# A change to a kernel

A Trainium2 kernel in Tile. Each change is traced through the code before it is run; then its result is given, and at the end why.

## The inputs

From the reference program:

~~~python
D_MODEL = 1024
BATCH = 1
SEQ = 1024
DEPTH = 1
D_CONV = D_MODEL // 2
D_POOL = D_MODEL // 2
D_SC = D_MODEL // 2
CONV_A_K = 31
SC_K = 3
POOL_WINDOWS = (2, 4, 8, 16)
N_POOL_GROUPS = len(POOL_WINDOWS)
POOL_GROUP_DIM = D_POOL // N_POOL_GROUPS
POOL_OUT_DIM = D_MODEL // N_POOL_GROUPS
MAX_WINDOW = max(POOL_WINDOWS)
N_BRANCH = 3
PROJ_SPLITS = (D_CONV, 2 * D_CONV, 2 * D_CONV + D_POOL, 2 * D_CONV + D_POOL + D_SC,
               2 * D_CONV + D_POOL + 2 * D_SC, 2 * D_CONV + D_POOL + 3 * D_SC)
D_IN_PROJ = 2 * D_CONV + D_POOL + 3 * D_SC + N_BRANCH * D_MODEL
N_MEM = 256
XATTN_HEADS = 4
XATTN_HEAD_DIM = D_MODEL // XATTN_HEADS
MOE_GROUPS = 4
EXPERTS_PER_GROUP = 4
N_EXPERTS = MOE_GROUPS * EXPERTS_PER_GROUP
EXPERT_TOP_K = 2
D_EXPERT = D_MODEL // 4
EPS = 1e-6
kernel_name = "hybrid_gated_conv_pool_shortconv_hiermoe"
~~~

The reference program's inputs, by name, type and shape:

~~~text
x: float32 [1, 1024, 1024]
mem: float32 [1, 256, 1024]
norm_mix_g: float32 [1, 1024]
w_in: float32 [1, 1024, 6144]
conv_a_w: float32 [1, 31, 512]
conv_a_b: float32 [1, 512]
ln_a_g: float32 [1, 512]
ln_a_b: float32 [1, 512]
w_a_out: float32 [1, 512, 1024]
w_pool_grp: float32 [1, 4, 128, 256]
pool_scale: float32 [1, 1024]
conv_c_w: float32 [1, 3, 512]
w_c_out: float32 [1, 512, 1024]
w_o: float32 [1, 1024, 1024]
norm_x_g: float32 [1, 1024]
norm_mem_g: float32 [1, 1024]
w_xq: float32 [1, 1024, 1024]
w_xkv: float32 [1, 1024, 2048]
w_xo: float32 [1, 1024, 1024]
norm_ffn_g: float32 [1, 1024]
w_rg: float32 [1, 1024, 4]
b_rg: float32 [1, 4]
w_re: float32 [1, 1024, 16]
b_re: float32 [1, 16]
w_e_gate: float32 [1, 16, 1024, 256]
w_e_up: float32 [1, 16, 1024, 256]
w_e_down: float32 [1, 16, 256, 1024]
norm_f_g: float32 [1024]
~~~

## The kernel

This version passes the check below. Parts that the changes do not touch are left out, as marked.

~~~python
from contextlib import ExitStack
import concourse.bass as bass
import concourse.tile as tile
from concourse import mybir
from concourse.bass import ds
from concourse.masks import make_identity
from concourse._compat import with_exitstack
F32 = mybir.dt.float32
F32R = mybir.dt.float32r
BF16 = mybir.dt.bfloat16
I32 = mybir.dt.int32
AF = mybir.ActivationFunctionType
OP = mybir.AluOpType
# ... lines 14 to 16 left out
P = 128
H = P // 2
D = 1024
S = 1024
KD = D // P
NT = S // P
NMEM = 256
NH = 4
NE = 16
# ... lines 26 to 28 left out
EPS = 1e-6
BIG = 1e30
NBLK = S // P
ORDER = [0, 4, 8, 12, 1, 5, 9, 13, 2, 6, 10, 14, 3, 7, 11, 15]
NF = 13
NB_MORE = NF * (NBLK - 2) + (NE - NF) * NBLK
# ... lines 35 to 41 left out
class Split:
    def __init__(self, hi, lo):
        self.hi = hi
        self.lo = lo
    def __getitem__(self, i):
        return Split(self.hi[i], self.lo[i])
def mm3(nc, outs, lhs, rhs, first, last):
    for o, r in zip(outs, rhs):
        nc.tensor.matmul(o, lhsT=lhs.hi, rhs=r.hi, start=first, stop=False)
    for o, r in zip(outs, rhs):
        nc.tensor.matmul(o, lhsT=lhs.hi, rhs=r.lo, start=False, stop=False)
    for o, r in zip(outs, rhs):
        nc.tensor.matmul(o, lhsT=lhs.lo, rhs=r.hi, start=False, stop=last)
class Stream:
# ... lines 56 to 67 left out
    def load_to(self, n):
        n = min(n, len(self.items))
        while self.n_dma < n:
            i = self.n_dma
            src = self.items[i][0]
# ... lines 73 to 76 left out
            r = r[:, :src.shape[1]]
            self.queue.dma_start(r, src)
            self.raw[i] = r
            self.n_dma += 1
    def split_to(self, n):
# ... lines 82 to 84 left out
        while self.n_split < n:
            i = self.n_split
            pool, th, tl, nb = self.rings_of(i)
            hi = pool.tile([P, D], F32R, tag=th, bufs=nb, name=f"wh{i}")
            lo = pool.tile([P, D], F32R, tag=tl, bufs=nb, name=f"wl{i}")
            raw = self.raw.pop(i)
            w = raw.shape[1]
            hi = hi[:, :w]
            lo = lo[:, :w]
            g = self.items[i][1]
            if g is None:
                e_hi, e_lo = self.units_of(i)
                if e_hi is nc.scalar:
                    e_hi.copy(hi, raw)
                else:
                    e_hi.tensor_copy(hi, raw)
                e_lo.tensor_tensor(lo, raw, hi.bitcast(F32), op=OP.subtract)
            else:
                nc.scalar.activation(hi, raw, AF.Copy, scale=g)
                nc.vector.scalar_tensor_tensor(lo, raw, g, hi.bitcast(F32), op0=OP.mult, op1=OP.subtract)
            self.got[i] = Split(hi, lo)
# ... lines 106 to 110 left out
def kernel_body(ctx: ExitStack, tc: tile.TileContext, x, mem, rows, cols, w_in, w_ac,
# ... lines 112 to 114 left out
    pe, act, dve, pool_e = nc.tensor, nc.scalar, nc.vector, nc.gpsimd
    dram = ctx.enter_context(tc.tile_pool(name="dram", bufs=1, space=DRAM))
    kv_d = dram.tile([4, P, D], F32, name="kv_d")
    x1_d = dram.tile([S, D], F32, name="x1_d")
    t_d = dram.tile([S + P, D], F32, name="t_d")
    x2_d = dram.tile([S + 4 * P, D], F32, name="x2_d")
# ... lines 121 to 125 left out
    sm = psums.enter_context(tc.tile_pool(name="sm", bufs=2, space=PSUM))
    small = ctx.enter_context(tc.tile_pool(name="small", bufs=2))
# ... lines 128 to 137 left out
    ident2 = colt[:, 0:H]
# ... lines 139 to 141 left out
    def rstd_of(ss, name, n=1, y=None, base=EPS):
        pool = small if y is None else mo
        v = pool.tile([P, NT], F32, tag="v", bufs=2, name=f"v_{name}")[:, :n]
        if y is None:
            y = pool.tile([P, NT], F32, tag="y", bufs=2, name=f"y_{name}")[:, :n]
        pool_e.tensor_scalar(v, ss, 1.0 / D, base, op0=OP.mult, op1=OP.add)
        pool_e.tensor_tensor(y, v, minus_half[:, :n], op=OP.pow)
        return y
    def sumsq(src, junk, name):
        ss = small.tile([P, 1], F32, tag="ss", name=f"ss_{name}")
        act.activation(junk, src, AF.Square, accum_out=ss)
        return ss
    def transposes(src, name, n=8):
        ps = acc_tile(f"tr_{name}")
        for k in range(n):
            pe.transpose(ps[:, k * P:(k + 1) * P], src[:, k * P:(k + 1) * P], ident)
        return ps
    def split_into(dst, src):
        act.copy(dst.hi, src)
        dve.tensor_tensor(dst.lo, src, dst.hi.bitcast(F32), op=OP.subtract)
# ... lines 162 to 167 left out
    hT = Split(hpool.tile([P, KD, S], F32R, name="hTh"), hpool.tile([P, KD, S], F32R, name="hTl"))
# ... lines 169 to 174 left out
    def load_rows(key, src, queue):
        t = pp.tile([P, D], F32, tag="xr", bufs=5, name=f"xr_{key}")
        xr[key] = t
        queue.dma_start(t, src)
# ... lines 179 to 189 left out
    dve.memset(epst, EPS)
# ... lines 191 to 200 left out
    def prep_square(key, b, i, n):
        if i == 0:
            sums[b] = small.tile([P, n], F32, tag="ssb", name=f"ssb{b}")
        act.activation(junk, xr[key], AF.Square, accum_out=sums[b][:, i:i + 1])
    def prep_rstd(b, n):
        rstds[b] = rstd_of(sums[b], b, n)
# ... lines 207 to 219 left out
    for h in range(2):
        src = {4 * h + k: mps[h][:, k * NMEM:(k + 1) * NMEM] for k in range(4)}
        for k in src:
            act.activation(memT.hi[:, k, :], src[k], AF.Copy, scale=col("gm", k))
        if h == 0:
            st.split_to(1)
        for k in src:
            dve.scalar_tensor_tensor(memT.lo[:, k, :], src[k], col("gm", k), memT.hi[:, k, :].bitcast(F32),
                                     op0=OP.mult, op1=OP.subtract)
# ... lines 229 to 234 left out
    nc.sync.dma_start(g_mix, rows[0:1, :].to_broadcast([P, D]))
# ... lines 236 to 241 left out
        ps = sm.tile([P, 512], F32, tag="sm", name="rbm_ps")
# ... lines 243 to 296 left out
    for c in range(16):
# ... lines 298 to 304 left out
        if c == 0:
            for k in range(KD):
                pe.matmul(o, lhsT=w.hi[:, k * P:(k + 1) * P], rhs=memT.hi[:, k, :], start=k == 0, stop=False)
                pe.matmul(o, lhsT=w.hi[:, k * P:(k + 1) * P], rhs=memT.lo[:, k, :], start=False, stop=False)
            for k in range(KD):
                pe.matmul(o, lhsT=w.lo[:, k * P:(k + 1) * P], rhs=memT.hi[:, k, :], start=False, stop=k == KD - 1)
# ... lines 311 to 320 left out
        if c % 4 == 3:
            ev = pp.tile([P, D], F32, tag="ev", bufs=2, name=f"kvev{c}")
            dve.tensor_tensor(ev.rearrange("p (c m) -> p c m", c=4), ps.rearrange("p (c m) -> p c m", c=4),
                              rbm[:, None, :].to_broadcast([P, 4, NMEM]), op=OP.mult)
# ... lines 325 to 342 left out
    def fill(n):
        for _ in range(n):
            if fillers:
                fillers.pop(0)()
    conv = [ap_.tile([P, S], F32, name=f"conv{i}") for i in range(4)]
    def queue_conv(i, glu):
        def tap0():
            dve.tensor_scalar(conv[i], glu[:, 0:S], col("conv_w", i * TAPS), col("conv_b", i),
                              op0=OP.mult, op1=OP.add)
        fillers.append(tap0)
        for k in range(1, TAPS):
            fillers.append(lambda k=k: dve.scalar_tensor_tensor(
                conv[i], glu[:, k:k + S], col("conv_w", i * TAPS + k), conv[i], op0=OP.mult, op1=OP.add))
# ... lines 356 to 378 left out
    def stage_a(i):
        proj(("in", T_AG + i), ev_sig(("a", i)), 5)
        def ev(ps):
            glu = ap_.tile([P, PADA + S], F32, tag="glu", bufs=2, name=f"glu{i}")
            pool_e.memset(glu[:, 0:PADA], 0.0)
            dve.tensor_tensor(glu[:, PADA:PADA + S], ps, sig.pop(("a", i)), op=OP.mult)
            queue_conv(i, glu)
        proj(("in", T_AV + i), ev, 5)
    def stage_p(g):
        w = 2 << g
        bh = mp.tile([P, S], F32R, tag="bh", bufs=4, name=f"ph{g}")
        bl = mp.tile([P, S], F32R, tag="bl", bufs=4, name=f"pl{g}")
        pooled = Split(bh, bl)
        def ev_u(ps):
            u = tmp_tile(f"u{g}", D + PADP)
            pool_e.memset(u[:, 0:PADP], 0.0)
            act.copy(u[:, PADP:], ps)
            s = u
            lo = 0
            sh = 1
            while sh < w:
                nx = tmp_tile(f"s{g}_{sh}", D + PADP)
                dve.tensor_tensor(nx[:, lo + sh:], s[:, lo + sh:], s[:, lo:D + PADP - sh], op=OP.add)
                lo += sh
# ... lines 403 to 405 left out
            dve.scalar_tensor_tensor(r, s[:, PADP:], 1.0 / w, u[:, PADP:], op0=OP.mult, op1=OP.subtract)
            c0 = CW["cinv"] + g * 16
            dve.tensor_tensor(r[:, 0:16], s[:, PADP:PADP + 16], colt[:, c0:c0 + 16], op=OP.mult)
            dve.tensor_tensor(r[:, 0:16], r[:, 0:16], u[:, PADP:PADP + 16], op=OP.subtract)
# ... lines 410 to 425 left out
    def stage_c1(i):
        loc = {}
        def ev_x(ps):
            t = tmp_tile(f"cx{i}")
            act.copy(t, ps)
            loc["x"] = t
        def ev_c(ps):
            p = tmp_tile(f"cp{i}", 2 + S)
            pool_e.memset(p[:, 0:2], 0.0)
            dve.tensor_tensor(p[:, 2:2 + S], ps, loc["x"], op=OP.mult)
            c = tmp_tile(f"cc{i}")
            dve.tensor_scalar(c, p[:, 0:S], col("conv_c", 3 * i), None, op0=OP.mult)
            for k in (1, 2):
                dve.scalar_tensor_tensor(c, p[:, k:k + S], col("conv_c", 3 * i + k), c, op0=OP.mult, op1=OP.add)
            loc["c"] = c
        def ev_b(ps):
            c = loc["c"]
            dve.tensor_tensor(c, ps, c, op=OP.mult)
            b = Split(mp.tile([P, S], F32R, tag="bh", bufs=4, name=f"cbh{i}"),
                      mp.tile([P, S], F32R, tag="bl", bufs=4, name=f"cbl{i}"))
# ... lines 446 to 450 left out
    def stage_out(br, tg, j, bvec):
        proj(("in", tg + j), ev_sig((br, j)), 4)
        def mm():
            w = mst.get(W_ITEM[("out", br, j // 2)])
            ps = acc_tile(f"pso{br}_{j}")
# ... lines 456 to 459 left out
        def mm_halves():
            w = mst.get(W_ITEM[("out", br, j // 2)])
            pss = []
            for c0 in (0, 512):
                ps = sm.tile([P, 512], F32, tag="sm", name=f"pso{br}_{j}_{c0}")
# ... lines 465 to 485 left out
    def ln_queue():
# ... lines 487 to 499 left out
        def f_cen(i, h):
            sl = conv[i][:, h * 512:(h + 1) * 512]
            dve.tensor_tensor(sl, sl, loc["mean", h], op=OP.subtract)
        def f_sq(i):
            q = tmp_tile(f"lnsq{i}")
            act.activation(q, conv[i], AF.Square)
# ... lines 506 to 516 left out
        def f_newton(h):
# ... lines 518 to 522 left out
            for _ in range(2):
                dve.scalar_tensor_tensor(q, var, EPS, y, op0=OP.add, op1=OP.mult)
# ... lines 525 to 562 left out
    def split_s():
        fill(len(fillers))
        for i in range(4):
            b = Split(mp.tile([P, S], F32R, tag="bh", bufs=4, name=f"sh{i}"),
                      mp.tile([P, S], F32R, tag="bl", bufs=4, name=f"sl{i}"))
# ... lines 568 to 572 left out
    for n, (wi, mm, ev, nf) in enumerate(steps):
# ... lines 574 to 583 left out
        if n == 2:
            for dst in (t_d, out):
                nc.sync.dma_start(dst[S:S + P, :], zeros)
            for g in range(4):
                x2_rows.append(nc.sync.dma_start(x2_d[S + g * P:S + (g + 1) * P, :], zeros))
# ... lines 589 to 591 left out
        ps = mm()
# ... lines 593 to 595 left out
    rp = ctx.enter_context(tc.tile_pool(name="rp", bufs=1, reuse_waits="tile"))
# ... lines 597 to 600 left out
    pool_e.memset(atp.tile([P, 32], F32, name="shift"), 0.0)
# ... lines 602 to 619 left out
    def raw_of_ring(i):
# ... lines 621 to 623 left out
        return (ringp, "raw2", 4) if q < 7 else (mo, "raw3", N_RAW3)
# ... lines 625 to 659 left out
    cnti = rp.tile([P, NE + 4], I32, name="cnti")
    cntf = rp.tile([P, NE + 4], F32, name="cntf")
    res = {}
    def res_load(g, src):
        t = atp.tile([P, D], F32, tag="res", bufs=3, name=f"res{g}")
        nc.sync.dma_start(t, src[(g % NT) * P:(g % NT + 1) * P, :])
        res[g] = t
    def routing_loads():
        nc.sync.dma_start(grow, rows[1:2, :].to_broadcast([P, D]))
        nc.sync.dma_start(w_rt, w_r)
        nc.sync.dma_start(b_rt, b_r.to_broadcast([P, 20]))
        small_int = dict(allow_small_or_imprecise_dtypes=True)
        pool_e.iota(iota256, pattern=[[1, 256]], base=0, channel_multiplier=0, **small_int)
        pool_e.iota(desc, pattern=[[-1, NE]], base=NE, channel_multiplier=0, **small_int)
        pool_e.iota(tokp[:, 0, :], pattern=[[0, NT]], base=0, channel_multiplier=1, **small_int)
        pool_e.iota(tokp[:, 1, :], pattern=[[P, NT]], base=0, channel_multiplier=0, **small_int)
        pool_e.iota(idxf, pattern=[[0, 2], [0, NE]], base=S, channel_multiplier=1, **small_int)
        for k in range(2):
            pool_e.iota(tokr[:, k, :, 1:3], pattern=[[P, NT], [P, 2]], base=-S, channel_multiplier=0, **small_int)
        pool_e.iota(gcol, pattern=[[0, 2], [P, 4], [0, 4]], base=0, channel_multiplier=0, **small_int)
        pool_e.iota(trif, pattern=[[1, P]], base=0, channel_multiplier=-1, **small_int)
    def routing_consts():
# ... lines 682 to 684 left out
        dve.tensor_tensor(ident2, ident[:, 0:H], ident[:, H:P], op=OP.add)
# ... lines 686 to 690 left out
    def act_split(name):
        return Split(atp.tile([P, KD, P], F32R, tag="ah", bufs=2, name=f"ah{name}"),
                     atp.tile([P, KD, P], F32R, tag="al", bufs=2, name=f"al{name}"))
# ... lines 694 to 698 left out
        dve.tensor_tensor(r, ps, r, op=OP.add)
# ... lines 700 to 705 left out
    def w_norm(t):
        x1, xn, ss = live.pop(("x1", t))
        dve.tensor_scalar(xn, x1, rstd_of(ss, f"w{t}"), None, op0=OP.mult)
# ... lines 709 to 711 left out
    def tr_back(key, t):
        ps = transposes(live.pop((key, t)), f"{key}{t}")
        act.copy(slot(t), k8(ps))
    def post_s(ps, t):
# ... lines 716 to 721 left out
        for h in range(NH):
            sl = slice(h * NMEM, (h + 1) * NMEM)
            act.activation(pr[:, sl], ps[:, sl], AF.Exp, scale=sc, bias=mx[:, h:h + 1],
                           accum_out=sums[:, h:h + 1])
        live["e", t] = pr, sums
    def s_norm(t):
        pr, sums = live.pop(("e", t))
        dve.reciprocal(sums, sums)
        for h in range(NH):
            sl = slice(h * NMEM, (h + 1) * NMEM)
            dve.tensor_scalar(pr[:, sl], pr[:, sl], sums[:, h:h + 1], None, op0=OP.mult)
        live["s", t] = pr
    def post_v(ps, t):
        x2, xn, ss = post_norm(ps, 16 + t, x2_d, "v")
        r = rstd_of(ss, f"v{t}")
# ... lines 737 to 749 left out
    def v_tr(t):
        ps = transposes(res[16 + t], f"v{t}")
        tT = row_tile(f"tT{t}")
        act.copy(tT, ps)
# ... lines 754 to 761 left out
    def v_choice(t, pr):
# ... lines 763 to 767 left out
        dve.tensor_tensor(ml, lg[:, t, 4:20].rearrange("p (g e) -> p g e", g=4),
                          gsel[:, :, None].to_broadcast([P, 4, 4]), op=OP.add)
# ... lines 770 to 776 left out
    def v_rank(t):
# ... lines 778 to 784 left out
        for k, s in ((0, s1), (1, s2)):
            dve.scalar_tensor_tensor(junk, s[:, t, :], 1.0, prk[:, 0:NE], op0=OP.mult, op1=OP.mult,
                                     accum_out=r12[:, k, t:t + 1])
# ... lines 788 to 791 left out
        for k, s in ((0, s1), (1, s2)):
            si.append(sml.tile([P, 3, NE], BF16, tag=f"si{k}", name=f"si{k}_{t}"))
            dve.tensor_tensor(si[k], s[:, t:t + 1, :].to_broadcast([P, 3, NE]),
                              tokr[:, k, t, :, None].to_broadcast([P, 3, NE]), op=OP.mult)
# ... lines 796 to 816 left out
        ps = acc_tile(f"{name}{t}")
# ... lines 818 to 831 left out
        ps = gemm("w", t, w, mid)
# ... lines 833 to 842 left out
    for i in range(KD):
        wq = ast.get(I_WQ + i)
        ps = acc_tile(f"A{i}")
# ... lines 846 to 854 left out
        act.activation(a.hi, ps, AF.Copy, scale=col("gx", i))
        dve.scalar_tensor_tensor(a.lo, ps, col("gx", i), a.hi.bitcast(F32), op0=OP.mult, op1=OP.subtract)
# ... lines 857 to 864 left out
        ps = gemm("s", t, wa, mid)
# ... lines 866 to 883 left out
        ps = acc_tile(f"VW{j}")
# ... lines 885 to 907 left out
        ps = gemm("v", t, wv, mid)
# ... lines 909 to 920 left out
    ss = small.tile([P, 1], F32, tag="ss", name="ss_v7a")
    ss2 = small.tile([P, 1], F32, tag="ss", name="ss_v7b")
    ph = [acc_tile(f"v7_{h}")[:, 0:512] for h in range(2)]
    seven = {}
    def cols(h):
        return slice(h * 512, (h + 1) * 512)
    def add_half(h):
        dve.tensor_tensor(x2[:, cols(h)], ph[h], x2[:, cols(h)], op=OP.add)
        act.activation(xn[:, cols(h)], x2[:, cols(h)], AF.Square, accum_out=(ss, ss2)[h])
        (dve if h else pool_e).tensor_tensor(xgr[:, cols(h)], x2[:, cols(h)], grow[:, cols(h)], op=OP.mult)
    def tr_half(h):
# ... lines 932 to 935 left out
        act.copy(tT7[:, cols(h)], seven["tr"][:, cols(h)])
# ... lines 937 to 942 left out
                f()
    ast.load_to(EW + 2 * T7)
    add_half(1)
    x2_rows.append(nc.sync.dma_start(x2_d[T7 * P:, :][0:P, :], x2))
    pool_e.tensor_scalar(ss, ss, 1.0 / D, EPS, op0=OP.mult, op1=OP.add)
    rstd7 = rstd_of(ss2, "v7", base=ss)
    rt7 = sm.tile([P, 512], F32, tag="sm", name="rt7")
    logits(rt7, tT7, range(4))
    tr_half(1)
    v_slots(6)
    act.activation(xn, xgr, AF.Copy, scale=rstd7)
    act.dma_start(t_d[T7 * P:S, :], xn)
    logits(rt7, tT7, range(4, 8))
    live["v", T7] = rstd7
    v_choice(T7, rt7)
    v_rank(7)
    v_slots(7)
    ET = mybir.EngineType
    CALC = [ET.PE, ET.Activation, ET.DVE]
    CALC_P = CALC + [ET.Pool]
    pc = sm.tile([P, 512], F32, tag="sm", name="pc")
    pe.matmul(pc[:, 0:NE], lhsT=ones, rhs=msum, start=True, stop=True)
    SLOTS = {"y": (0, 1, 2)}
    mslots = {"y": 0}
    x_free, x_slot = [3, 4, 5, 6, 7], {}
    def mslot(kind):
        i = SLOTS[kind][mslots[kind] % len(SLOTS[kind])]
        mslots[kind] += 1
        return merged[:, i, :]
    xg = {}
    def tok_of_slot(e, b):
        return toki[:, b, ORDER[e]:ORDER[e] + 1]
    def w_of_slot(e, b):
        return wslot[:, b, ORDER[e]:ORDER[e] + 1]
    wtwice = gs.rearrange("p t g -> p (t g)")[:, 0:NE]
    def w_twice(e):
        return wtwice[:, ORDER[e]:ORDER[e] + 1]
    def count_of(e, engines):
        return nc.values_load(cnti[0:1, ORDER[e]:ORDER[e] + 1], engines=engines, min_val=0, max_val=S)
    def by_rows(e, b, move, n=None):
        idx = tok_of_slot(e, b)
        if b == 0 or n:
            n = n or P
            move(n, idx[0:n])
            return
        with tc.If(count_of(e, [ET.Pool]) > P + H) as cmp:
            move(P, idx)
        with cmp.Else():
            move(H, idx[0:H])
    def gather_rows(dst, src, e, b, n=None):
        by_rows(e, b, n=n, move=lambda n, idx: pool_e.indirect_dma_start(
            out=dst[0:n], out_offset=None, in_=src[:, :], in_offset=bass.IndirectOffsetOnAxis(ap=idx, axis=0)))
    x2_row = idxf.bitcast(I32)
    adds = []
    def in_order(i, g):
        tc.chain_iter_dep(f"x2_{g}", i.ins)
    def after(i, j):
        tc.add_manual_dep(i.ins, j.ins.name, mybir.DependencyInfo(mybir.DependencyClass.Sync, mybir.DependencyReason.DATA),
                          reason="rows of x2")
    def x2_mark():
        i = pool_e.memset(between, 0.0)
        for g in range(4):
            in_order(i, g)
        return i
    def add_rows(ys, e, b, n):
        pool_e.memset(between, 0.0)
        g = ORDER[e] // 4
        i = pool_e.indirect_dma_start(
            out=x2_d[:, :], out_offset=bass.IndirectOffsetOnAxis(ap=x2_row[0:n, b, ORDER[e]:ORDER[e] + 1], axis=0),
            in_=ys[0:n], in_offset=None, compute_op=OP.add)
        for j, gj in adds:
            if gj != g:
                tc.declare_no_dep(i.ins, j.ins, reason="different rows")
        in_order(i, g)
        adds.append((i, g))
    def gather(e, b):
        x_slot[e, b] = x_free.pop(0)
        xg[e, b] = merged[:, x_slot[e, b], :]
        gather_rows(xg[e, b], t_d, e, b)
    def gathered_used(e, b):
# ... lines 1023 to 1030 stand in the diff
            gather(e, 1)
    gather_second(0)
    gather(1, 0)
    gather_second(1)
    def x_tr(src, ps):
        for k in range(KD):
            pe.transpose(ps[k // 4][:, k % 4 * P:(k % 4 + 1) * P], src[:, k * P:(k + 1) * P], ident)
    def x_split(ps, dst):
        for h in range(2):
            split_into(dst[h], ps[h].rearrange("p (k c) -> p k c", k=4))
    def x_in(src, ps, dst):
        x_tr(src, ps)
        x_split(ps, dst)
    def gate_up(xs, w, ps):
        for h in range(2):
            for x, y in (("hi", "hi"), ("hi", "lo"), ("lo", "hi")):
                for k in range(4):
                    c0 = (k % 2) * 512
                    pe.matmul(ps, lhsT=getattr(xs[h], x)[:, k, :], rhs=getattr(w[2 * h + k // 2], y)[:, c0:c0 + 512],
                              start=(h, k, x, y) == (0, 0, "hi", "hi"), stop=(h, k, x) == (1, 3, "lo"))
        return ps
    wfull = xpool.tile([P, 2, NT, NE], F32, name="wfull")
    wpart = xpool.tile([P, 2, NT, 3, NE], BF16, name="wpart")
    gv = xpool.tile([P, NT], F32, name="gv")
    e4 = xpool.tile([P, NT, 4], F32, name="e4")
    dve.tensor_tensor(e4, lg[:, :, 0:4], gm[:, :, None].to_broadcast([P, NT, 4]), op=OP.subtract)
    act.activation(e4, e4, AF.Exp)
    dve.tensor_tensor(m2, m2, m1, op=OP.subtract)
    act.activation(m2, m2, AF.Exp)
    act.activation(cntf[:, NE + 1:NE + 2], cntf[:, NE + 1:NE + 2], AF.Silu)
    dve.tensor_reduce(gv, e4, axis=AX.X, op=OP.add)
    dve.tensor_scalar(m1, m2, 1.0, None, op0=OP.add)
    dve.tensor_tensor(gv, gv, m1, op=OP.mult)
    dve.reciprocal(w12[:, 0, :], gv)
    dve.tensor_tensor(w12[:, 1, :], w12[:, 0, :], m2, op=OP.mult)
    for k, s in ((0, s1), (1, s2)):
        dve.tensor_tensor(wfull[:, k], s, w12[:, k, :, None].to_broadcast([P, NT, NE]), op=OP.mult)
    for c in range(3):
        dve.tensor_copy(wpart[:, :, :, c, :], wfull)
        if c < 2:
            dve.tensor_tensor(wfull, wfull, wpart[:, :, :, c, :], op=OP.subtract)
    ast.split_to(EW + 6)
    xp = act_split("x0")
    xs0 = [xp[:, 4 * h:4 * h + 4, :] for h in range(2)]
    pxe = [acc_tile(f"xe0_{h}")[:, 0:512] for h in range(2)]
    warm = sm.tile([P, 512], F32, tag="sm", name="warm")
    for _ in range(8):
        pe.matmul(warm, lhsT=ones, rhs=oneh[:, 0, 0:2, :].rearrange("p t s -> p (t s)"), start=True, stop=True)
    x_tr(xg[0, 0], pxe)
    gathered_used(0, 0)
    pw = sm.tile([P, 512], F32, tag="sm", name="pw")
    for b in range(2):
        o = pw[:, b * 3 * NE:(b + 1) * 3 * NE]
        for k in range(2):
            for t in range(NT):
                pe.matmul(o, lhsT=oneh[:, k, t, b * P:(b + 1) * P],
                          rhs=wpart[:, k, t].rearrange("p c e -> p (c e)"),
                          start=k == 0 and t == 0, stop=k == 1 and t == NT - 1)
    x_split(pxe, xs0)
    pw3 = pw[:, 0:6 * NE].rearrange("p (b c e) -> p b c e", b=2, c=3)
    dve.tensor_copy(wslot, pw3[:, :, 0, :])
    for c in (1, 2):
        dve.tensor_tensor(wslot, wslot, pw3[:, :, c, :], op=OP.add)
    dve.tensor_copy(wtwice[0:H, :], wslot[0:H, 1, :])
    dve.tensor_copy(wtwice[H:P, :], wslot[0:H, 1, :])
    dve.scalar_tensor_tensor(idxf, toki, float(S), gcol, op0=OP.is_ge, op1=OP.mult)
    dve.tensor_tensor(x2_row, toki, idxf, op=OP.add)
    ast.split_to(EW + 10)
    ast.load_to(EW + 18)
    w = [ast.get(EW + q) for q in range(6)]
    gu0 = gate_up(xs0, w, acc_tile("gu0")[:, 0:512])
    att.close()
    mo = ctx.enter_context(tc.tile_pool(name="mo", bufs=1, reuse_waits="tile"))
    def xs_tile(name):
        return [Split(mo.tile([P, 4, P], F32R, tag=f"xh{h}", bufs=2, name=f"xh{h}_{name}"),
                      mo.tile([P, 4, P], F32R, tag=f"xl{h}", bufs=2, name=f"xl{h}_{name}")) for h in range(2)]
    def act_of(ps, name):
        sg = mo.tile([P, 256], F32, tag="sg", bufs=2, name=f"sg{name}")
        act.activation(sg, ps[:, 0:256], AF.Silu)
        dve.tensor_tensor(sg, sg, ps[:, 256:512], op=OP.mult)
        return sg
    def gate_up_out(e, ps):
        if e == 0:
            gather(2, 0)
            gather_second(2)
            return act_of(ps, f"{e}")
        ast.split_to(EW + 6 * e + 8)
        ast.load_to(EW + 6 * e + 23)
# ... lines 1119 to 1125 stand in the diff
        return xs
    ast.load_to(EW + 23)
    sg = gate_up_out(0, gu0)
    xs1 = xs_tile("0b")
    xs0 = next_in(0, [sm.tile([P, 512], F32, tag="sm", name=f"xe1_{h}") for h in range(2)])
    psums.close()
    bank = ctx.enter_context(tc.tile_pool(name="bank", bufs=1, space=PSUM))
    def bank_tile(name, tag="bank"):
        t = bank.tile([P, 512], F32, tag=tag, bufs={"bank": 5, "at": 1, "y": 2}[tag], name=name)
        return t
    def bank_pair(name, tag="bank"):
        return [bank_tile(f"{name}_{h}", tag) for h in range(2)]
    at_all = bank_tile("at", "at")
    def act_tiles(name):
        return (at_all,
                Split(mo.tile([P, 2 * P], F32R, tag="aTh", bufs=3, name=f"aTh{name}"),
                      mo.tile([P, 2 * P], F32R, tag="aTl", bufs=3, name=f"aTl{name}")))
    def act_tr(sg, ps, aT):
        for f in range(2):
            pe.transpose(ps[:, f * P:(f + 1) * P], sg[:, f * P:(f + 1) * P], ident)
        split_into(aT, ps[:, 0:2 * P])
    def down(ps, aT, w, h, fs=(0, 1)):
        for f in fs:
            mm3(nc, [ps[h]], aT[:, f * P:(f + 1) * P],
                [w[4 + f][:, h * 512:(h + 1) * 512]], f == 0, f == 1)
    def x_split_half(ps, dst):
        for h in range(2):
            src = ps[h].rearrange("p (k c) -> p k c", k=4)[:, :, 0:H]
            xh = dst[h].hi
            act.copy(xh[:, :, 0:H], src)
            dve.tensor_tensor(xh[:, :, H:P], src, xh[:, :, 0:H].bitcast(F32), op=OP.subtract)
    def gate_up_half(xs, w, ps):
        for h in range(2):
            for y in ("hi", "lo"):
                for k in range(4):
                    c0 = (k % 2) * 512
                    pe.matmul(ps, lhsT=xs[h].hi[:, k, :], rhs=getattr(w[2 * h + k // 2], y)[:, c0:c0 + 512],
                              start=(h, k, y) == (0, 0, "hi"), stop=(h, k, y) == (1, 3, "lo"))
        return ps
# ... lines 1165 to 1171 stand in the diff
        act.activation(s, ps[:, 0:P], AF.Silu)
# ... lines 1173 to 1180 stand in the diff
                for y in ("hi", "lo"):
                    pe.matmul(ps[h], lhsT=aT.hi[:, f * P:(f + 1) * P], rhs=getattr(w[4 + f], y)[:, h * 512:(h + 1) * 512],
                              start=(f, y) == (0, "hi"), stop=(f, y) == (1, "lo"))
    def put_half(ps, e, buf):
        last_ones = e >= NF
        ys = fin[e, 1] if last_ones else mslot("y")
# ... lines 1187 to 1197 stand in the diff
    def y_out(ps, e, b):
        ys = mslot("y")
        for h in range(2):
            yh = ys[:, h * 512:(h + 1) * 512]
            if h == 1:
                dve.tensor_scalar(yh, ps[h], w_of_slot(e, b), None, op0=OP.mult)
            else:
                act.activation(yh, ps[h], AF.Copy, scale=w_of_slot(e, b))
        add_rows(ys, e, b, P)
    grow2 = mo.tile([P, D], F32, name="grow2")
    fjunk = mo.tile([P, D], BF16, name="fjunk")
# ... lines 1209 to 1220 stand in the diff
        pool, tag, nb = raw_of_ring(N_ITEMS + t)
        nat[t] = pool.tile([P, D], F32, tag=tag, bufs=nb, name=f"nat{t}")
        return nc.sync.dma_start(nat[t], x2_d[t * P:(t + 1) * P, :])
    def norm_squares(*ts):
        for t in ts:
            act.activation(fjunk, nat[t], AF.Square, accum_out=nsum[:, t:t + 1])
    def norm_rstd(t0, t1):
        rstd_of(nsum[:, t0:t1], f"n{t0}", t1 - t0, nrstd[:, t0:t1])
    def norm_scale(*ts):
        for t in ts:
            r = nrstd[:, t:t + 1]
            dve.scalar_tensor_tensor(nat[t], nat[t], r, grow2, op0=OP.mult, op1=OP.mult)
            nc.sync.dma_start(out[t * P:(t + 1) * P, :], nat[t])
    def f_home(e, b):
        if (e, b) in ((NF, 0), (NF, 1), (NF + 1, 0)):
            return 2 * (e - NF) + b
        return x_slot[{(NF + 1, 1): (NF, 1), (NE - 1, 0): (NE - 1, 0), (NE - 1, 1): (NF + 1, 1)}[e, b]]
    def rows_in(e, b, n=None):
        t = merged[:, f_home(e, b), :]
        gather_rows(t, x2_d, e, b, n)
        fin[e, b] = t
    def rows_out(dst, e, b, n=None):
        def move(n, idx):
            pool_e.memset(between, 0.0)
            i = pool_e.indirect_dma_start(
                out=dst[:, :], out_offset=bass.IndirectOffsetOnAxis(ap=idx, axis=0), in_=fin[e, b][0:n], in_offset=None,
                bounds_check=S - 1, oob_is_err=False)
            for j in scatters:
                tc.declare_no_dep(i.ins, j.ins, reason="different rows")
            scatters.append(i)
        by_rows(e, b, n=n, move=move)
    def final_add(ps, e, b):
        for h in range(2):
            f = fin[e, b][:, h * 512:(h + 1) * 512]
            dve.scalar_tensor_tensor(f, ps[h], w_of_slot(e, b), f, op0=OP.mult, op1=OP.add)
    def y_keep(ps, e):
        staged[e] = merged[:, x_slot[NF + 1, 0], :]
        act.activation(staged[e][:, 0:512], ps[0], AF.Copy, scale=w_of_slot(e, 0))
        dve.tensor_scalar(staged[e][:, 512:1024], ps[1], w_of_slot(e, 0), None, op0=OP.mult)
# ... lines 1260 to 1275 stand in the diff
        elif e < NF:
            y_out(ps, e, b)
        elif (e, b) == (NF, 0):
            y_keep(ps, e)
        else:
            final_add(ps, e, b)
        if b and NF <= e < E2:
            final_squares(e, b)
            final_rstd(e, b)
            final_scale(e, b)
    E0, E1, E2 = NF, NF + 1, NE - 1
# ... lines 1287 to 1307 stand in the diff
        n, q = (H, "h") if half else (P, "")
        src = xg[e, 1]
# ... lines 1310 to 1315 stand in the diff
            rows_in(e, 1, n)
        act_tr(sg, pa, aT)
        hook(e, "act")
        if last and own:
            down(yps, *last, 0, (1,))
            down(yps, *last, 1)
            put(yps, e - 1, 0)
        hook(e, "put")
        gu1 = (gate_up_half if half else gate_up)(xs1, w, bank_tile(f"gub{q}{e}"))
        if half:
            act_half(gu1, e, src)
        else:
            sg1 = act_of(gu1, f"b{e}")
        hook(e, "gate")
        if last and not own:
            down(yps, *last, 0, (1,))
            if not half:
                down(yps, *last, 1, (0,))
        pa1, aT1 = act_tiles(f"b{q}{e}")
        if own:
            yp0 = bank_pair(f"ya{q}{e}")
            down(yp0, aT, w, 0)
# ... lines 1338 to 1344 stand in the diff
            if half:
                down(yp0, aT, w, 1)
            hook(e, "act1")
            put(yp0, e, 0)
        else:
            hook(e, "act1")
        hook(e, "put0")
        if last and not own:
# ... lines 1353 to 1359 stand in the diff
            down(yp1, aT1, w, 1)
        put(yp1, e, 1, src if half else None)
        if end:
            final_squares(e, 1)
            final_rstd(e, 1)
            hook(e, "late")
            final_scale(e, 1)
# ... lines 1367 to 1372 stand in the diff
        hook(e, "act")
        if last:
            down(yps, *last, 1)
            put(yps, e - 1, 0)
        hook(e, "put")
        hook(e, "gate")
        hook(e, "act1")
        if own:
            yp0 = bank_pair(f"yc{e}")
            down(yp0, aT, w, 0)
            down(yp0, aT, w, 1)
            put(yp0, e, 0)
        hook(e, "put0")
        hook(e, "late")
    last = None
    for e in range(NE):
        own, end = e in (NF - 1, E2), e == E2
        w = [ast.get(EW + 6 * e + q) for q in range(6)]
        if e:
# ... lines 1392 to 1398 stand in the diff
        yps = bank_pair(f"y{e}", "y") if last else None
        if e:
            pa, aT = act_tiles(f"{e}")
        begun = dict(mslots)
        n_e = count_of(e, CALC_P + [ET.SP] if end else CALC_P)
        with tc.If(n_e > P) as cmp:
            with tc.If(n_e > P + H) as cmp2:
                two_blocks(e, False)
            used = dict(mslots)
            mslots.update(begun)
            with cmp2.Else():
                two_blocks(e, True)
        mslots.update(begun)
        with cmp.Else():
            one_block(e)
        mslots.update(used)
        gathered_used(e, 1)
        if e + 3 <= E2:
            gather_second(e + 3)
        ast.split_to(EW + 6 * e + 12)
        ast.load_to(EW + 6 * e + 26)
        if e == NF - 1:
            adds_done = x2_mark()
            rows_in(E0, 0)
            for t in range(NT):
                after(norm_load(t), adds_done)
        hook(e, "end")
        last = None if own else (aT, w)
    with tc.If(nc.values_load(cnti[0:1, NE:NE + 1], min_val=0, max_val=S) > 2 * P):
        oxs = xs_tile("o")
        oraw = [merged[:, q, :] for q in range(7)]
        ow = [Split(ringp.tile([P, D], F32R, tag="wh9", bufs=NB, name=f"owh{q}"),
                    ringp.tile([P, D], F32R, tag="wl9", bufs=NB, name=f"owl{q}")) for q in range(6)]
        bt = mo.tile([P, 2], I32, name="bt")
        bw = mo.tile([P, 6], I32, name="bw")
        pos = oraw[4].rearrange("p (i k t) -> p i k t", k=2, t=NT)
        posm, posd, over = pos[:, 0], pos[:, 1], pos[:, 2]
        posi = pos[:, 3].bitcast(I32)
        base, first, ojunk = [oraw[5][:, q * NE:(q + 1) * NE] for q in range(3)]
        entry = oraw[6][:, 0:4 * NT].bitcast(I32).rearrange("p (k t c) -> p k t c", k=2, t=NT)
        small_int = dict(allow_small_or_imprecise_dtypes=True)
        n_of = [NBLK - 2] * NF + [NBLK] * (NE - NF)
        b0_of = [sum(n_of[:e]) for e in range(NE)]
        f_tok = oraw[0][:, 0:NB_MORE * 2].rearrange("p (f c) -> p f c", c=2)
        i_tok = oraw[1][:, 0:NB_MORE * 2].bitcast(I32).rearrange("p (f c) -> p f c", c=2)
        f_row = oraw[2][:, 0:NB_MORE * 6].rearrange("p (f c) -> p f c", c=6)
        i_row = oraw[3][:, 0:NB_MORE * 6].bitcast(I32).rearrange("p (f c) -> p f c", c=6)
        pool_e.memset(f_tok, 0.0)
        pool_e.iota(f_tok[:, :, 0:1], pattern=[[0, NB_MORE], [0, 1]], base=S, channel_multiplier=1, **small_int)
        for e in range(NE):
            pool_e.iota(f_row[:, b0_of[e]:b0_of[e] + n_of[e], :], pattern=[[0, n_of[e]], [P, 6]], base=e * 6 * P,
                        channel_multiplier=1, **small_int)
        dve.tensor_copy(i_tok, f_tok)
        dve.tensor_copy(i_row, f_row)
        pool_e.dma_start(blk_d[0:NB_MORE * P, :].rearrange("(f p) c -> p f c", p=P), i_tok)
        pool_e.dma_start(row_d.rearrange("(f p) c -> p f c", p=P), i_row)
        for e in range(NE):
            f0 = (NBLK - n_of[e]) * P
            pool_e.memset(base[:, ORDER[e]:ORDER[e] + 1], float(b0_of[e] * P - f0))
            pool_e.memset(first[:, ORDER[e]:ORDER[e] + 1], float(f0))
        pool_e.iota(posd, pattern=[[0, 2], [0, NT]], base=NB_MORE * P, channel_multiplier=1, **small_int)
        for k, s in ((0, s1), (1, s2)):
            for t in range(NT):
                for v, o in ((base, posm), (first, over)):
                    dve.scalar_tensor_tensor(ojunk, s[:, t, :], 1.0, v, op0=OP.mult, op1=OP.mult,
                                             accum_out=o[:, k, t:t + 1])
        dve.tensor_tensor(posm, posm, r12, op=OP.add)
        dve.tensor_tensor(posm, posm, posd, op=OP.subtract)
        dve.tensor_tensor(over, r12, over, op=OP.is_ge)
        dve.tensor_tensor(posm, posm, over, op=OP.mult)
        dve.tensor_tensor(posi, posm, posd, op=OP.add)
        for k in range(2):
            dve.tensor_tensor(entry[:, k, :, 0], tokp[:, 0, :], tokp[:, 1, :], op=OP.add)
        dve.tensor_copy(entry[:, :, :, 1].bitcast(F32), w12)
        for k in range(2):
            for t in range(NT):
                pool_e.indirect_dma_start(
                    out=blk_d[:, :], out_offset=bass.IndirectOffsetOnAxis(ap=posi[:, k, t:t + 1], axis=0),
                    in_=entry[:, k, t, :], in_offset=None)
        w_rows = w_e.rearrange("e q p d -> (e q p) d")
        with tc.For_i(0, NB_MORE * P, P) as r:
            pool_e.dma_start(bt, blk_d[ds(r, P), :])
            pool_e.dma_start(bw, row_d[ds(r, P), :])
            rv = nc.values_load(bt[0:1, 0:1], min_val=0, max_val=S + P)
            with tc.If(rv < S):
# ... lines 1484 to 1490 left out
                x_in(oraw[0], bank_pair("xo"), oxs)
# ... lines 1492 to 1494 left out
                yo = bank_pair("yo")
# ... lines 1496 to 1503 left out
        norm_squares(*range(NT))
        norm_rstd(0, NT)
        norm_scale(*range(NT))
_ARGS = ["x", "mem", "rows", "cols", "w_in", "w_ac", "w_pool", "w_o", "w_q", "w_kv", "w_xo", "w_r", "b_r", "w_e"]
def _layout(inputs):
# ... lines 1509 to 1540 left out
    a["w_e"] = np.concatenate([gu, v["w_e_down"][0].reshape(NE, 2, P, D)], axis=1)[ORDER]
    return {n: np.ascontiguousarray(a[n]) for n in _ARGS}
def kernel(**inputs):
# ... lines 1544 to 1551 left out
    args.append(nc.dram_tensor("out_0_dram", (S + P, D), F32, kind="ExternalOutput").ap())
# ... lines 1553 to 1555 left out
    return np.asarray(r.results[0]["out_0_dram"])[:S].reshape(1, S, D)
~~~

## The check

Each version is built for the chip and then run in the instruction-level simulator with its race detector on. The run must end, and the outputs must be finite and agree with the reference within bounds. A version can fail by a data race, a semaphore race, a deadlock, NaN or inf, wrong values, a read of memory that it has not written, or a refusal by the build. The simulator fills memory that was never written with NaN and refuses most reads of bytes that still belong to an earlier tile. Tile gives a tile its slot at its first write; tiles of one tag take their slots in the order in which the code first writes them, while other ready work may be reordered; a deadlock over slots is found when the kernel is built.

## Change 1, to the kernel above

~~~diff
--- before.py
+++ after.py
@@ -1023,8 +1023,10 @@
         x_free.append(x_slot[e, b])
     gather(0, 0)
     dve.tensor_copy(cntf[:, 0:NE], pc[:, 0:NE])
+    dve.memset(cntf[:, NE:], 0.0)
     dve.tensor_reduce(cntf[:, NE:NE + 1], cntf[:, 0:NE], axis=AX.X, op=OP.max)
-    dve.memset(cntf[:, NE + 1:], 0.0)
+    dve.tensor_tensor(cntf[:, NE + 2:NE + 3], cntf[:, ORDER[NF]:ORDER[NF] + 1], cntf[:, ORDER[NF + 1]:ORDER[NF + 1] + 1],
+                      op=OP.max)
     dve.tensor_copy(cnti, cntf)
     def gather_second(e):
         with tc.If(count_of(e, [ET.Pool]) > P):
@@ -1119,7 +1121,9 @@
         return act_of(ps, f"{e}")
     def next_in(e, ps):
         xs = xs_tile(f"{e + 1}")
-        x_in(xg[e + 1, 0], ps, xs)
+        x_tr(xg[e + 1, 0], ps)
+        if e == 0:
+            x_split(ps, xs)
         gathered_used(e + 1, 0)
         if e + 3 <= NE - 1:
             gather(e + 3, 0)
@@ -1165,7 +1169,7 @@
     def act_half(ps, e, buf):
         act.copy(buf[:, 0:256], ps[:, 0:256])
         dve.tensor_scalar(buf[:, 256:512], ps[:, 256:512], w_twice(e), None, op0=OP.mult)
-    def act_tr_half(buf, ps, aT):
+    def act_tr_half(buf, ps, aT, apart):
         for f in range(4):
             pe.matmul(ps[:, f * H:(f + 1) * H], lhsT=buf[:, f * P:(f + 1) * P], rhs=ident2, start=True, stop=True)
         s, a = buf[:, 512:640], buf[:, 640:768]
@@ -1173,8 +1177,9 @@
         dve.tensor_tensor(a, s, ps[:, P:2 * P], op=OP.mult)
         ah = aT.hi.rearrange("p (f c) -> p f c", f=2)
         a = a.rearrange("p (f c) -> p f c", f=2)
+        al = aT.lo.rearrange("p (f c) -> p f c", f=2)[:, :, 0:H] if apart else ah[:, :, H:P]
         act.copy(ah[:, :, 0:H], a)
-        dve.tensor_tensor(ah[:, :, H:P], a, ah[:, :, 0:H].bitcast(F32), op=OP.subtract)
+        dve.tensor_tensor(al, a, ah[:, :, 0:H].bitcast(F32), op=OP.subtract)
     def down_half(ps, aT, w):
         for h in range(2):
             for f in range(2):
@@ -1187,11 +1192,10 @@
         for h in range(2):
             c = slice(h * 512, (h + 1) * 512)
             yh = ys[0:H, c]
-            act.copy(buf[0:H, c], ps[h][H:P, :])
             if last_ones:
                 dve.tensor_tensor(yh, ps[h][0:H, :], yh, op=OP.add)
-                dve.tensor_tensor(yh, buf[0:H, c], yh, op=OP.add)
             else:
+                act.copy(buf[0:H, c], ps[h][H:P, :])
                 dve.tensor_tensor(yh, ps[h][0:H, :], buf[0:H, c], op=OP.add)
         if not last_ones:
             add_rows(ys, e, 1, H)
@@ -1209,12 +1213,12 @@
     pa, aT = act_tiles("0")
     nsum = mo.tile([P, NT], F32, name="nsum")
     nrstd = mo.tile([P, NT], F32, name="nrstd")
-    fsum = mo.tile([P, NE - NF, 2, 2], F32, name="fsum")
+    fsum = mo.tile([P, 2, NE - NF], F32, name="fsum")
     between = mo.tile([P, 1], F32, name="between")
     stores_done = x2_mark()
     for i in x2_rows:
         after(stores_done, i)
-    frstd = mo.tile([P, NE - NF, 2], F32, name="frstd")
+    frstd = mo.tile([P, 2, NE - NF], F32, name="frstd")
     N_ITEMS = EW + 6 * NE
     nat, fin, staged, scatters = {}, {}, {}, []
     def norm_load(t):
@@ -1260,16 +1264,13 @@
     def kept_add(e):
         dve.tensor_tensor(fin[e, 0], fin[e, 0], staged[e], op=OP.add)
     def final_squares(e, b):
-        for h in range(2):
-            f = fin[e, b][:, h * 512:(h + 1) * 512]
-            act.activation(fjunk[:, 0:512], f, AF.Square, accum_out=fsum[:, e - NF, b, h:h + 1])
-    def final_rstd(e, b):
-        ss = fsum[:, e - NF, b]
-        pool_e.tensor_scalar(ss[:, 0:1], ss[:, 0:1], 1.0 / D, EPS, op0=OP.mult, op1=OP.add)
-        rstd_of(ss[:, 1:2], f"f{e}_{b}", 1, frstd[:, e - NF, b:b + 1], base=ss[:, 0:1])
+        act.activation(fjunk, fin[e, b], AF.Square, accum_out=fsum[:, b, e - NF:e - NF + 1])
+    def final_rstd(e, b, n=1):
+        c = slice(e - NF, e - NF + n)
+        rstd_of(fsum[:, b, c], f"f{e}_{b}", n, frstd[:, b, c])
     def final_scale(e, b):
         f = fin[e, b]
-        dve.scalar_tensor_tensor(f, f, frstd[:, e - NF, b:b + 1], grow2, op0=OP.mult, op1=OP.mult)
+        dve.scalar_tensor_tensor(f, f, frstd[:, b, e - NF:e - NF + 1], grow2, op0=OP.mult, op1=OP.mult)
     def put(ps, e, b, half=None):
         if half is not None:
             put_half(ps, e, half)
@@ -1287,21 +1288,24 @@
     def hook(e, place):
         for f in HOOKS.get((e - NE, place), []):
             f()
-    def rows_of(e):
-        with tc.If(count_of(e, [ET.Pool]) > P):
-            rows_out(out, e, 1)
+    def second_rows_out():
+        n = nc.values_load(cnti[0:1, NE + 2:NE + 3], engines=[ET.Pool], min_val=0, max_val=S)
+        with tc.If(n > P):
+            rows_out(out, E0, 1, P)
+            rows_out(out, E1, 1, P)
+    def finish(e):
+        final_scale(e, 0)
         rows_out(out, e, 0)
     HOOKS = {
         (-3, "end"): [lambda: rows_in(E1, 0)],
         (-2, "end"): [lambda: rows_in(E2, 0), lambda: norm_squares(0, 1), lambda: norm_rstd(0, 2)],
         (-1, "act"): [lambda: norm_squares(2, 3), lambda: norm_rstd(2, 4), lambda: norm_scale(0, 1)],
-        (-1, "put"): [lambda: kept_add(E0), lambda: norm_squares(4, 5), lambda: norm_rstd(4, 6), lambda: norm_scale(2, 3)],
-        (-1, "gate"): [lambda: norm_squares(6, 7), lambda: norm_rstd(6, 8), lambda: norm_scale(4, 5)],
-        (-1, "act1"): [lambda: final_squares(E0, 0), lambda: final_rstd(E0, 0), lambda: norm_scale(6, 7),
-                       lambda: final_squares(E1, 0), lambda: final_rstd(E1, 0), lambda: final_scale(E0, 0),
-                       lambda: rows_of(E0), lambda: final_scale(E1, 0), lambda: rows_of(E1)],
-        (-1, "put0"): [lambda: final_squares(E2, 0), lambda: final_rstd(E2, 0)],
-        (-1, "late"): [lambda: final_scale(E2, 0), lambda: rows_out(out, E2, 0)],
+        (-1, "put"): [lambda: kept_add(E0), lambda: norm_squares(4), lambda: norm_scale(2, 3)],
+        (-1, "gate"): [lambda: norm_squares(5), lambda: norm_rstd(4, 6)],
+        (-1, "act1"): [lambda: norm_scale(4, 5), lambda: norm_squares(6, 7), lambda: norm_rstd(6, 8)],
+        (-1, "put0"): [lambda: norm_scale(6, 7), lambda: final_squares(E0, 0), lambda: final_squares(E1, 0),
+                       lambda: final_squares(E2, 0), lambda: final_rstd(E0, 0, 3)],
+        (-1, "late"): [second_rows_out, lambda: finish(E0), lambda: finish(E1), lambda: finish(E2)],
     }
     def two_blocks(e, half):
         own, end = e in (NF - 1, E2), e == E2
@@ -1310,6 +1314,8 @@
         xb = bank_pair(f"xb{q}{e}")
         x_tr(src, xb)
         (x_split_half if half else x_split)(xb, xs1)
+        if e and not end:
+            x_split(xe, xs0)
         if last:
             down(yps, *last, 0, (0,))
         if e >= NF:
@@ -1338,7 +1344,7 @@
             if not half:
                 down(yp0, aT, w, 1)
         if half:
-            act_tr_half(src, pa1, aT1)
+            act_tr_half(src, pa1, aT1, e >= NF)
         else:
             act_tr(sg1, pa1, aT1)
         if own:
@@ -1353,7 +1359,7 @@
             down(yps, *last, 1, (0, 1) if half else (1,))
             put(yps, e - 1, 0)
         yp1 = bank_pair(f"yb{q}{e}")
-        if half:
+        if half and e < NF:
             down_half(yp1, aT1, w)
         else:
             down(yp1, aT1, w, 0)
@@ -1367,6 +1373,8 @@
             rows_out(out, e, 1, n)
     def one_block(e):
         own = e in (NF - 1, E2)
+        if e and e != E2:
+            x_split(xe, xs0)
         if last:
             down(yps, *last, 0)
         act_tr(sg, pa, aT)
@@ -1392,7 +1400,8 @@
             sg = gate_up_out(e, gate_up(xs0, w, bank_tile(f"gu{e}", "bank" if e > 1 else "y")))
             xs1 = xs0
             if not end:
-                xs0 = next_in(e, bank_pair(f"xe{e + 1}"))
+                xe = bank_pair(f"xe{e + 1}")
+                xs0 = next_in(e, xe)
         if e == NF - 3:
             nc.sync.dma_start(grow2, rows[2:3, :].to_broadcast([P, D]))
         hook(e, "pre")
~~~

### Trace

1. The hunks, in order.
- a. `cntf[:, NE:]` is zeroed first; column 18 becomes the larger count of experts `ORDER[13]`=7 and `ORDER[14]`=11; it is copied to `cnti`.
- b. `next_in` transposes into PSUM but splits into `xs` only for e == 0.
- c, d. `act_tr_half` gains `apart`: the low part goes to `aT.lo[:, :, 0:H]` rather than `ah[:, :, H:P]`.
- e. `put_half` drops the fold of `ps[h][H:P]` for e >= NF.
- f, g. `fsum` and `frstd` become [P, 2, 3]; one Square over 1024 columns; `final_rstd` takes n.
- h. `second_rows_out` and `finish` replace `rows_of`; the hooks of e = 15 are reordered.
- i, l. `x_split(xe, xs0)` is added inside `two_blocks` and `one_block`.
- j, k. For e >= NF the half path passes `apart` and uses `down` in place of `down_half`.
- m. `xe` names the PSUM pair, tag "bank", 5 slots.

2. Hunk a. `cntf` is [P, 20]. The memset covers 16..19, the reduce writes 16, the max writes 18 from columns 7 and 11, all before `tensor_copy(cnti, cntf)`. Both inputs start at partition 0. Column 17, read by the Silu, is still zeroed. Nothing here is read unwritten.

3. Hunks b, i, l, m: is every `xs0` written before `gate_up(xs0, ...)`? For e = 0 `next_in` splits. For e = 1..14 both halves of `two_blocks` and `one_block` split. For e = 15 there is no next expert. `xs1 = xs0` comes before the rebinding, so `xs1` is the consumed tile and `xs0` the new one; tag `xh0` has 2 slots and two live tiles. The new tile is first written inside an arm, as `aT` from `act_tiles(f"{e}")` is; all three arms write all of it.

4. Bank count. `xe` now stays live into the If. At e = 2, `gu2` takes one slot, `xe3` two; `gu2` is read by `act_of` before the If and frees. Inside, `xb` takes two: 4 of 5 slots. `gub` takes the fifth. `xe` is split before `yp0` or `yp1` is asked for. At e = 12 (own), `gub`, `yp0` ×2 and `yp1` ×2 follow. If `xe` is only released at the end of the If block, three slots remain. Then `xb` frees after its split, `gub` after `act_of` or `act_half`, `yp0` takes two, and `yp1` needs two, one of them from `yp0`. `put(yp0, e, 0)` is traced before `yp1 = bank_pair(...)`, so that slot frees with no cycle. No deadlock follows.

5. Hunks c, d, j, k for e = 13, 14, 15 on the half path. `down` calls `mm3` with `aT[:, f * P:(f + 1) * P]` as the stationary operand, all 128 columns of both `hi` and `lo`. The new tile `aT1` comes from `act_tiles(f"b{q}{e}")`. With `apart`, the writes are `act.copy(ah[:, :, 0:H], a)` and `dve.tensor_tensor(al, ...)` with `al` cut to `0:H`. Columns 64..127 and 192..255 of both `aT1.hi` and `aT1.lo` have no writer under that name. Before the change `ah[:, :, H:P]` held the low part and `down_half` read `hi` only. So the first matmul of `down(yp1, aT1, w, 0)` reads 64 columns that still belong to the slot's earlier tile (tags `aTh`/`aTl`, 3 slots). Those columns feed only PSUM partitions 64..127, which `put_half` no longer reads, so the values would be right; the read itself is the fault. It runs only when the count of expert 7, 11 or 15 lies in 129..192.

6. How often? 1024 tokens × 2 choices over 16 experts gives a mean of 128 per expert. A count above 128 is about even odds for each, and most such counts are below 193. One of three experts on the half path is likely, though the counts are not printed.

7. Does the passing code make a read of the same kind? `put_half` writes `fin[e, 1][0:H]`, `rows_in(e, 1, n)` fills 64 rows, and `final_squares(e, 1)` reads all 128 partitions. `fin` is a slice of `merged`, one long-lived tile written in full earlier, so those bytes are its own. `aT1` is a fresh ring tile, so that case does not cover step 5.

8. Hunk e. For e >= NF, `mm3` adds hi·hi, hi·lo and lo·hi into partitions 0..63. The routing weight enters in `act_half` through `w_twice(e)`. One add into `yh` is the right sum.

9. Hunks f, g. `fjunk` is [P, D], matching `fin`. `final_rstd(E0, 0, 3)` reads `fsum[:, 0, 0:3]`, written by the three `final_squares` just before it in "put0". `fin[E1, 0]` is complete at `put(yps, e - 1, 0)`, before "put"; `fin[E2, 0]` at `put(yp0, e, 0)`, before "put0". `rstd_of` supplies 1/D and EPS; n = 3 fits `v` of width 8. The b = 1 columns are written in the arm that reads them.

10. Hunk h, norms. Squares 4 ("put") and 5 ("gate") precede `norm_rstd(4, 6)`; scale 4, 5 follows; squares 6, 7 and their rstd precede `norm_scale(6, 7)`. All eight stores to `out` are traced before the first scatter in "late".

11. `second_rows_out` scatters 128 rows of `fin[E0, 1]` and `fin[E1, 1]` when either count exceeds 128. If one expert went through `one_block`, `fin` still names a `merged` slice set at trace time. Its block-1 indices rest on `toki`, whose fill is left out; `idxf` starts at `base=S`, and `bounds_check=S - 1, oob_is_err=False` drops such rows. Homes: `f_home(NF, 1)` = 1, written by `y_out` earlier; `f_home(NF + 1, 1)` = `x_slot[NF, 1]`. In the `two_blocks` arm of e = 15, `rows_in(15, 1)` uses `x_slot[NF + 1, 1]`, a different slot. With n given, `by_rows` moves P rows; after a half gather, rows 64..127 carry padding indices. The scatters are declared independent and hit different real rows. No fault shows from the printed lines.

12. Weighing. The split move, bank count, hooks and reshaped sums close. The open fault is step 5: on the half path of experts 13 to 15 in loop order, `lhsT` covers columns of `aT1.hi` and `aT1.lo` that the tile never wrote, which the simulator refuses as bytes of an earlier tile. It is certain on every schedule once such a count falls in 129..192, and it is absent otherwise. The forecast is a read of unwritten or stale memory at the first matmul of `down(yp1, aT1, w, 0)`.

Verdict before the run: it reads memory that it has not written, or goes out of bounds (chance of passing: 25 in 100).

### Result

The version read memory that it had not written, or went out of bounds.

~~~text
RuntimeError: Attempt to read data for sbuf tensor aThbh15_12835 (id: 1270) accessed memory that's potentially conflicting with
  - aTh12_11635 (line 1145, id: 1181)
~~~

## Trying a fix

Step 5 found this fault: `aThbh15` is the `hi` tile of `act_tiles` for e = 15 on the half path, and `aTh12` is the earlier tile whose bytes its unwritten columns still hold. A repair can limit `down` there to the `H` written columns of each block.

~~~diff
--- before.py
+++ after.py
@@ -1149,7 +1149,7 @@
             pe.transpose(ps[:, f * P:(f + 1) * P], sg[:, f * P:(f + 1) * P], ident)
         split_into(aT, ps[:, 0:2 * P])
-    def down(ps, aT, w, h, fs=(0, 1)):
+    def down(ps, aT, w, h, fs=(0, 1), m=P):
         for f in fs:
-            mm3(nc, [ps[h]], aT[:, f * P:(f + 1) * P],
+            mm3(nc, [ps[h][0:m, :]], aT[:, f * P:f * P + m],
                 [w[4 + f][:, h * 512:(h + 1) * 512]], f == 0, f == 1)
     def x_split_half(ps, dst):
@@ -1363,6 +1363,6 @@
             down_half(yp1, aT1, w)
         else:
-            down(yp1, aT1, w, 0)
-            down(yp1, aT1, w, 1)
+            down(yp1, aT1, w, 0, m=H if half else P)
+            down(yp1, aT1, w, 1, m=H if half else P)
         put(yp1, e, 1, src if half else None)
         if end:
~~~

With `m=H` the matmuls read columns 0..63 and 128..191 of `hi` and `lo`, all written by `act_tr_half`, and fill PSUM partitions 0..63, the only ones `put_half` reads for e >= NF. Other calls keep 128 columns. No tile is added. The stationary operand of 64 columns is new here, and the scatters in "late" came after the stop, so a fault hidden there remains the main risk. Chance of passing: 83 in 100.

The patched version passed the check.

The run confirms that the half path of e = 15, the one the message names, passes once `down` reads `H` columns of each block; the patched version was not run on a chip. The patch cures the fault: the unwritten columns are no longer read. It adds no order, keeps the whole change, and leaves the other calls of `down` at `m=P`. That the 64-column operand is new here is likely only, since many lines are left out. No hunk was tested alone.

## Why change 1 failed

The deciding rule is the simulator's, as the check states it: most reads of bytes that still belong to an earlier tile are refused, and this matmul's read of `lhsT` was one, although the result of those columns is not used. In the passing kernel `ah[:, :, H:P]` held the low part and `down_half` read `hi` alone, so every column read had been written. By `lhsT.T @ rhs` (the Trainium skill, "TensorE: Matmul & The Clock Gate"), the stale columns could not reach the partitions in use, so only the checker objects.

The trace in hindsight. Step 5 decided it, with the right tile and columns. The result settles the doubt of step 6, an estimate from unprinted counts: the count of loop expert 15 lay in 129..192. Step 4 assumed when slots are released inside an If arm, step 7 assumed that `merged` is written in full in left-out lines, and step 11 rested on the left-out fill of `toki`. The patched version differs only in `down` and its two calls for `yp1`, so it keeps those lines, and it passes the simulator on these inputs. That does not test arms that the counts do not take. The trace named no second fault, and the run showed none.

To carry over. When a change sends a tile to a different matmul routine, compare the columns that the new `lhsT` slices read, in `hi` and in `lo`, with the columns written under that tile's name. Most reads of a ring tile past its written part, a matmul's `lhsT` among them, are refused by the simulator where those bytes still belong to an earlier tile, even if the affected output partitions are never used.
